# A two-layer encoder with attention, depthwise convolution and gated feed-forward blocks

A Trainium2 kernel in raw Bass, and a series of changes to it. Each change is traced through the code, then its result is given.

Weights stream through a ring of `RING` = 4 slots. ScalarE's `highs` forms the high half of each slot, VectorE (even slots) and GpSimd (odd slots) form the low half, and TensorE multiplies the halves and raises `w_used` once per slot, which frees the `w_hi` place for the slot four later. In the first mixer, ScalarE and VectorE handle keys, queries, softmax and heads while a 31-tap convolution over eight channel blocks runs between the weight steps. VectorE sums some blocks in `conv_acc`, and ScalarE products that GpSimd adds into `cv` form the others. Semaphores such as `tap_done`, `product_ready`, `pool_tap_done`, `t_read` and `pair_read` order the engines, and waits on an engine's own semaphores, such as `tap_done`, order its reads behind its own earlier writes.

## The inputs

The reference program's inputs, by name, type and shape:

~~~text
x: float32 [1, 256, 2048]
mix_norm_g: float32 [2, 2048]
ffn_norm_g: float32 [2, 2048]
hy_w_in: float32 [1, 2048, 3328]
hy_w_out: float32 [1, 2048, 2048]
conv_dw_w: float32 [1, 31, 1024]
conv_dw_b: float32 [1, 1024]
conv_ln_g: float32 [1, 1024]
conv_ln_b: float32 [1, 1024]
q_norm_g: float32 [1, 64]
k_norm_g: float32 [1, 64]
attn_sinks: float32 [1, 16]
sc_w_in: float32 [1, 2048, 6144]
sc_conv_w: float32 [1, 3, 2048]
sc_w_out: float32 [1, 2048, 2048]
ffn_w_gate: float32 [2, 2048, 5632]
ffn_w_up: float32 [2, 2048, 5632]
ffn_w_down: float32 [2, 5632, 2048]
~~~

## The kernel

This version passes the check below. Parts that the changes do not touch are left out, as marked.

~~~python
from contextlib import ExitStack
import concourse.bass as bass
from concourse import mybir
F32 = mybir.dt.float32
F32R = mybir.dt.float32r
ALU = mybir.AluOpType
ACT = mybir.ActivationFunctionType
AX_X = mybir.AxisListType.X
P = 128
NB = 512
RING = 4
SLOT_K = 2
HB = NB // 2
HALF_K = 2 * SLOT_K
PRODUCTS = 8
RMS_EPS = 1e-6
LN_EPS = 1e-5
def ds(start, size):
    return bass.ds(start, size)
class Plan:
    def __init__(self):
        self.slots = 0
        self.pair_uses = [0, 0, 0]
        self.jobs = {}
        self.groups = {}
        self.bank_uses = [0, 0]
        self.highs = {}
        self.lows = {}
    def job(self, name, pair, k_tiles, adds=False, slot_k=SLOT_K):
        if adds:
            self.pair_uses[pair] -= 1
        self.jobs[name] = (self.slots, pair, self.pair_uses[pair])
        self.slots += k_tiles // slot_k
        self.pair_uses[pair] += 1
    def group(self, name, high=False, low=False):
        n = len(self.groups)
        self.groups[name] = (n, n % 2, self.bank_uses[n % 2])
        self.bank_uses[n % 2] += 1
        if high:
            self.split(name, low)
    def split(self, name, low=True):
        self.highs[name] = len(self.highs)
        if low:
            self.lows[name] = len(self.lows)
def encoder_kernel(nc, x_in, w_in, w_out, sc_in, sc_out, w_gate, w_up, w_down, cols_in, tables_in, out):
    SEQ, D = x_in.shape
    FF = w_gate.shape[2]
    DEPTH = w_gate.shape[0]
    TT = SEQ // P
    KD = D // P
    KF = FF // P
    NJ = D // NB
    NF = FF // NB
    BK = NB // P
    CHUNK, HD, HQ, HKV = 64, 64, 16, 2
    GQ = HQ // HKV
    AW = HQ * HD
    CC = D - AW
    KC = CC // P
    TAPS = 31
    PAD = TAPS - 1
    KVW = HKV * HD
    assert TT == 2 and DEPTH == 2 and KVW == P and 2 * KVW == HB and CC == 2 * NB and AW == 2 * NB
    SD = KD // SLOT_K
    SN = KD // HALF_K
    SF = KF // SLOT_K
    SH = SD // 2
    MIXG, FFNG = 0, DEPTH * KD
    DWW = FFNG + DEPTH * KD
    DWB = DWW + KC * TAPS
    LNG = DWB + KC
    LNB = LNG + KC
    SCW = LNB + KC
    QG = SCW + 3 * KD
    KG = QG + HD
    SINK = KG + HD
    NCOLS = SINK + HQ
# ... lines 78 to 91 left out
    OUT_ORDER = ((0, 0), (0, 1), (1, 0), (1, 1), (0, 2), (1, 2), (0, 3), (1, 3))
    for g, nb in OUT_ORDER:
        plan.job(("attn_out", g, nb), nb % 2, KC // 2, adds=(g == 1))
    P_GROUPS = (2, 4, 2, 4)
    P_BEFORE = (0, 2, 6, 8)
    def plan_queries(g):
        for t in range(TT):
            plan.group(("qT", g, t))
    def plan_scores(hh):
        for r in range(4):
            plan.group(("sc", hh, r))
    def plan_probs(hh):
        for r in range(P_GROUPS[hh]):
            plan.group(("p", hh, r))
    def plan_heads(g):
        for t in range(TT):
            plan.group(("o", g, t), high=True)
# ... lines 109 to 150 left out
    JOB, GROUP, HIGH, LOW, SLOTS = plan.jobs, plan.groups, plan.highs, plan.lows, plan.slots
    assert SLOTS % RING == 0
    assert all(JOB[("gate", la, 0)][0] % RING == 0 for la in range(DEPTH)) and JOB[("cg", 0)][0] % RING == 0
    with ExitStack() as ctx:
        def sb(name, shape, dt=F32, stack=ctx):
            return stack.enter_context(nc.sbuf_tensor(name, shape, dt))
        def sem(name):
            return ctx.enter_context(nc.semaphore(name))
# ... lines 159 to 178 left out
        with ExitStack() as early:
            mT_hi = sb("mT_hi", [P, KD, SEQ], F32R, early)
            mT_lo = sb("mT_lo", [P, KD, SEQ], F32R, early)
            uT = sb("uT", [P, KC, PAD + SEQ], F32, early)
            cv = sb("cv", [P, KC, SEQ], F32, early)
            products = sb("products", [P, PRODUCTS, SEQ], F32, early)
            qT = sb("qT", [P, GQ, SEQ], F32, early)
            kT = sb("kT", [P, HKV, SEQ], F32, early)
            kv_tok = sb("kv_tok", [P, TT, 2 * KVW], F32, early)
            k_twice = sb("k_twice", [P, TT, HKV, 2, HD], F32, early)
            q_tok = sb("q_tok", [P, TT, AW], F32, early)
            scores = [sb("scores0", [P, GQ, P], F32, early), sb("scores1", [P, GQ, SEQ], F32, early)]
            ln_v = sb("ln_v", [P, SEQ], F32, early)
            ones = sb("ones", [P, P], F32, early)
            k_gain = sb("k_gain", [P, HD], F32, early)
            qk_ms = [sb(f"qk_ms{n}", [P, TT, HKV if n == 0 else GQ], F32, early) for n in range(3)]
            qk_r = [sb(f"qk_r{n}", [P, TT, HKV if n == 0 else GQ], F32, early) for n in range(3)]
            qk_t = [sb(f"qk_t{n}", [P, TT, HKV if n == 0 else GQ], F32, early) for n in range(3)]
            top = sb("top", [P, TT, GQ], F32, early)
            neg_top = sb("neg_top", [P, TT, GQ], F32, early)
            sink_d = sb("sink_d", [P, TT, GQ], F32, early)
            sink_e = sb("sink_e", [P, TT, GQ], F32, early)
            den = sb("den", [P, TT, GQ], F32, early)
            rden = sb("rden", [P, TT, GQ], F32, early)
        with ExitStack() as late:
            yT_hi = sb("yT_hi", [P, KF, SEQ], F32R, late)
            yT_lo = sb("yT_lo", [P, KF, SEQ], F32R, late)
        with ExitStack() as late:
            zT_hi = sb("zT_hi", [P, KD, SEQ], F32R, late)
            zT_lo = sb("zT_lo", [P, KD, SEQ], F32R, late)
            bg_tok = sb("bg_tok", [P, TT, NB], F32, late)
            cT = sb("cT", [P, BK, 2 + SEQ], F32, late)
            zc = sb("zc", [P, BK, SEQ], F32, late)
        ln_sq = q_tok[:, :, :].rearrange("p t (c k) -> p (t c) k", k=SEQ)
        probs = scaled[:, :, :, :].rearrange("p t k n -> p t (k n)")
        q_sq = mixed[:, :, :]
        ln_r, ln_t = junk[:, 0:SEQ], junk[:, SEQ:2 * SEQ]
        LATE_JOBS = [(name, h) for h in range(2) for name in ("g1", "a1")]
        pool_taps = [(c, k) for k in range(TAPS) for c in (0, 1)] + [(4, k) for k in range(TAPS)]
        dve_taps = [(c, k) for k in range(TAPS) for c in (2, 3)]
        U0_TAPS = len(dve_taps)
        dve_taps += [(5, k) for k in range(TAPS)]
        U1_TAPS = len(dve_taps)
        dve_taps += [(c, k) for k in range(TAPS) for c in (6, 7)]
        ALL_TAPS = len(dve_taps)
        acc_place = {2: 0, 3: 1, 5: 0, 6: 1, 7: 0}
        FIRST_TAP, SECOND_TAPS = JOB["kv"][0] + 5, JOB[("g1", 0)][0] + 13
        def products_by(s):
            first = max(0, min(2 * (s - FIRST_TAP + 1), 2 * TAPS))
            return first + max(0, min(3 * (s - SECOND_TAPS + 1) // 2, TAPS))
        def pool_adds(n):
            return sum(k > 0 for _, k in pool_taps[:n + 1])
        pairs = [[ctx.enter_context(nc.psum_tensor(f"pair{p}_{t}", [P, NB], F32)) for t in range(TT)]
                 for p in range(3)]
        tbank = [ctx.enter_context(nc.psum_tensor(f"tbank{b}", [P, NB], F32)) for b in range(2)]
        conv_acc = pairs[2][0]
        heads_acc = pairs[2][1]
        x_loaded = [sem(f"x_loaded{b}") for b in range(NJ)]
        cols_loaded = sem("cols_loaded")
        tables_loaded = sem("tables_loaded")
        w_loaded = [sem(f"w_loaded{r}") for r in range(RING)]
        w_hi_ready = sem("w_hi_ready")
        w_lo_even = sem("w_lo_even")
        w_lo_odd = sem("w_lo_odd")
# ... lines 243 to 274 left out
        stored = sem("stored")
        def col(c, n=1):
            return cols[:, c:c + n]
        def tok(t):
            return slice(t * P, (t + 1) * P)
        def blk(b):
            return slice(b * NB, (b + 1) * NB)
        def bank4(b):
            return tbank[b][:, :].rearrange("p (k n) -> p k n", n=P)
        block = ctx.enter_context(nc.Block())
        @block.sync
        def _(sp):
            def place_free(s, per=0, rep=0):
                if s >= RING:
                    sp.wait_ge(w_lo_odd if s % 2 else w_lo_even, (s - RING) // 2 + 1 + (per // 2) * rep)
            def load_slot(s, source, cols_n=NB):
                r = s % RING
                sp.dma_start(w_raw[:, r, :, 0:cols_n], source).then_inc(w_loaded[r], 16)
# ... lines 293 to 347 left out
                             xs[:, :, blk(nb)]).then_inc(stored, 16)
            sp.wait_ge(stored, 16 * NJ)
        @block.gpsimd
        def _(pool):
            nc.gpsimd.memset(ones[:, :], 1.0 / CC).then_inc(ones_ready, 1)
            def low(s, place):
                pool.wait_ge(w_hi_ready, s + 1)
                nc.gpsimd.tensor_tensor(w_lo[:, place, :, :], w_raw[:, place, :, :],
                                        w_hi[:, place, :, :].bitcast(F32), ALU.subtract).then_inc(w_lo_odd, 1)
            def add_taps(a, b):
                for n in range(a, min(b, len(pool_taps))):
                    c, k = pool_taps[n]
                    if k == 0:
                        continue
                    pool.wait_ge(product_ready, n + 1)
                    if k > 1:
                        pool.wait_ge(pool_tap_done, pool_adds(pool_taps.index((c, k - 1))))
                    nc.gpsimd.tensor_tensor(cv[:, c, :], products[:, n % PRODUCTS, :], cv[:, c, :],
                                            ALU.add).then_inc(pool_tap_done, 1)
            first_ffn = JOB[("gate", 0, 0)][0]
            for s in range(1, first_ffn, 2):
                low(s, s % RING)
                add_taps(products_by(s - 2), products_by(s))
            with pool.Fori(first_ffn // RING, SLOTS // RING) as i:
                for r in range(1, RING, 2):
                    low(RING * i + r, r)
        @block.tensor
        def _(pe):
            def slots(job, q0, q1, hi, lo, k0=0, per=0, rep=0, pair_per=0, n=NB, last=None, adds=False):
                s0, pair, uses = JOB[job]
                last = q1 if last is None else last
                if q0 == 0 and not adds and (uses or pair_per):
                    pe.wait_ge(pair_read[pair], uses + pair_per * rep)
                for q in range(q0, q1):
                    s = s0 + q
                    r = s % RING
                    pe.wait_ge(w_lo_odd if s % 2 else w_lo_even, s // 2 + 1 + (per // 2) * rep)
                    for kk in range(SLOT_K):
                        k = k0 + SLOT_K * q + kk
                        first, end = (q == 0 and kk == 0 and not adds), (q == last - 1 and kk == SLOT_K - 1)
                        for t in range(TT):
# ... lines 389 to 391 left out
                            mm = nc.tensor.matmul(o, lo[:, k, tok(t)], w_hi[:, r, kk, 0:n], start=False, stop=end)
                    mm.then_inc(w_used, 1)
            def narrow(job, q0, q1):
                s0, pair, uses = JOB[job]
                if q0 == 0:
                    pe.wait_ge(pair_read[pair], uses)
                for q in range(q0, q1):
                    s = s0 + q
                    r = s % RING
                    pe.wait_ge(w_lo_odd if s % 2 else w_lo_even, s // 2 + 1)
                    for kk in range(HALF_K):
                        k = HALF_K * q + kk
                        at, c = kk // 2, slice(kk % 2 * HB, (kk % 2 + 1) * HB)
                        for t in range(TT):
# ... lines 406 to 408 left out
                            mm = nc.tensor.matmul(o, xT_lo[:, k, tok(t)], w_hi[:, r, at, c], start=False,
                                                  stop=(k == KD - 1))
                    mm.then_inc(w_used, 1)
            def bank_free(group, per=0, rep=0):
                _, b, uses = GROUP[group]
                if uses:
                    pe.wait_ge(t_read[b], uses + per * rep)
                return b
            def transposes(group, sources, per=0, rep=0):
                b = bank_free(group, per, rep)
                for n, source in enumerate(sources):
                    mm = nc.tensor.transpose(tbank[b][:, n * P:(n + 1) * P], source, ident)
                mm.then_inc(t_ready, 1)
            def x_transposes(norm, b):
                for t in range(TT):
                    transposes(("x", norm, b, t),
                               [xs[:, t, b * NB + k * P:b * NB + (k + 1) * P] for k in range(BK)])
            def x_split(norm, b):
                pe.wait_ge(lo_ready, LOW[("x", norm, b, TT - 1)] + 1)
            def read_out(job, per=0, rep=0):
                _, pair, uses = JOB[job]
                pe.wait_ge(pair_read[pair], uses + 1 + per * rep)
            def block_transposes(name, source, per=0, rep=0):
                for t in range(TT):
                    transposes(name + (t,), [source[:, t, k * P:(k + 1) * P] for k in range(BK)], per, rep)
            pe.wait_ge(tables_loaded, 16)
            def x_arrived(b):
                pe.wait_ge(x_loaded[b], 16)
                x_transposes(0, b)
            x_arrived(0)
            x_arrived(1)
            def keys_of(t):
                return P if t == 0 else SEQ
            def query_transposes(g):
                pe.wait_ge(qk_normed, 2 + g)
                for t in range(TT):
                    transposes(("qT", g, t), [q_tok[:, t, (4 * g + j) * P:(4 * g + j + 1) * P] for j in range(4)])
# ... lines 446 to 483 left out
            def heads_transposes(g):
                for t in range(TT):
                    pe.wait_ge(o_ready, 2 * g + t + 1)
                    transposes(("o", g, t), [q_tok[:, t, (4 * g + k) * P:(4 * g + k + 1) * P] for k in range(4)])
            for b in range(NJ):
# ... lines 489 to 497 left out
            slots("q0", 0, 6, xT_hi, xT_lo, last=SD)
            pe.wait_ge(qk_normed, 1)
            transposes("kT", [k_twice[:, t, g, :, :].rearrange("p w d -> p (w d)")
                              for g in range(HKV) for t in range(TT)])
# ... lines 502 to 510 left out
            def late(q0, q1):
                for q in range(q0, q1):
                    narrow(LATE_JOBS[q // SN], q % SN, q % SN + 1)
            def u1_transposes(h):
                read_out(("a1", h))
                transposes(("u1", h), [mixed[:, t, h * HB + k * P:h * HB + (k + 1) * P]
                                       for k in range(BK // 2) for t in range(TT)])
# ... lines 518 to 547 left out
            late(15, 16)
            def attn_out(n, q0, q1):
                g, nb = OUT_ORDER[n]
                slots(("attn_out", g, nb), q0, q1, mT_hi, mT_lo, k0=KC + KC // 2 * g, last=2 if g else SD,
                      adds=(g == 1))
            def heads_split(g):
                for t in range(TT):
                    _, b, uses = GROUP[("o", g, t)]
                    pe.wait_ge(t_read[b], uses + 1)
            heads_split(0)
            value_products(3, 0, 2)
            prob_transposes(3, 2, 4)
            attn_out(0, 0, 1)
            u1_transposes(1)
            value_products(3, 2, 4)
            attn_out(0, 1, 2)
            attn_out(1, 0, 1)
            heads_transposes(1)
            attn_out(1, 1, 2)
            heads_split(1)
            for n in range(2, len(OUT_ORDER)):
                attn_out(n, 0, 2)
            pe.wait_ge(ones_ready, 1)
            b = bank_free("mean")
            for c in range(KC):
                if (c, TAPS - 1) in dve_taps:
                    pe.wait_ge(tap_done, dve_taps.index((c, TAPS - 1)) + 1)
                else:
                    pe.wait_ge(pool_tap_done, pool_adds(pool_taps.index((c, TAPS - 1))))
                mm = nc.tensor.matmul(tbank[b][:, 0:SEQ], ones[:, :], cv[:, c, :], start=(c == 0), stop=(c == KC - 1))
            mm.then_inc(t_ready, 1)
            b = bank_free("var")
            for c in range(KC):
                if c % 2 == 0:
                    pe.wait_ge(ln_sq_ready, c // 2 + 1)
                mm = nc.tensor.matmul(tbank[b][:, 0:SEQ], ones[:, :], ln_sq[:, c, :], start=(c == 0), stop=(c == KC - 1))
            mm.then_inc(t_ready, 1)
            for nb in range(NJ):
                job = ("conv_out", nb)
                if nb == 0:
                    for q in range(SH):
                        pe.wait_ge(lo_ready, LOW[("ln", q)] + 1)
                        slots(job, q, q + 1, mT_hi, mT_lo, last=SH)
                else:
                    slots(job, 0, 2, mT_hi, mT_lo, last=SH)
                    read_out(("conv_out", nb - 1))
                    x_transposes(1, nb - 1)
                    slots(job, 2, SH, mT_hi, mT_lo)
            def first_block(job, norm, last_out, last=SD):
                for b in range(2):
                    x_split(norm, b)
# ... lines 599 to 605 left out
            def ffn(layer, norm, last_out, norm_after):
# ... lines 607 to 615 left out
                for nb in range(NJ):
# ... lines 617 to 625 left out
                    if nb == 0:
                        for t in range(TT):
                            _, b, uses = GROUP[("y", layer, NF - 1, t)]
                            pe.wait_ge(t_read[b], uses + 1)
                    slots(job, SF - 2, SF, yT_hi, yT_lo)
            ffn(0, 1, ("conv_out", NJ - 1), 2)
# ... lines 632 to 648 left out
            for nb in range(NJ):
                job = ("sc_out", nb)
                if nb == 0:
                    pe.wait_ge(lo_ready, LOW[("z", NJ - 2, TT - 1)] + 1)
                slots(job, 0, 4, zT_hi, zT_lo, last=SD)
                if nb == 0:
                    read_out(("bg", NJ - 1))
                    block_transposes(("z", NJ - 1), bg_tok)
                    slots(job, 4, 6, zT_hi, zT_lo, last=SD)
                    pe.wait_ge(lo_ready, LOW[("z", NJ - 1, TT - 1)] + 1)
                    slots(job, 6, SD, zT_hi, zT_lo)
                else:
# ... lines 661 to 665 left out
        def _(act):
            steps = [0]
            def link(ins):
                steps[0] += 1
                ins.then_inc(act_step, 1)
                act.wait_ge(act_step, steps[0])
            def highs(s_from, s_to, per=0, rep=0):
                for s in range(s_from, min(s_to, SLOTS)):
                    r = s % RING
                    act.wait_ge(w_loaded[r], 16 * (s // RING + 1) + (16 * per // RING) * rep)
                    if s >= RING:
                        act.wait_ge(w_used, s - RING + 1 + per * rep)
                    nc.scalar.activation(w_hi[:, r, :, :], w_raw[:, r, :, :], ACT.Copy).then_inc(w_hi_ready, 1)
            def job_done(job, per=0, rep=0, slots=SD):
                s0, pair, _ = JOB[job]
                act.wait_ge(w_used, s0 + slots + per * rep)
                return pair
            def high_of_scaled(name, dest, k, t, per=0, rep=0, bank_per=0, scaled_t=None):
                _, b, uses = GROUP[name]
                act.wait_ge(t_read[b], uses + 1 + bank_per * rep)
                nc.scalar.activation(dest[:, k, tok(t)], scaled[:, t, :, :], ACT.Copy).then_inc(hi_ready, 1)
            def x_highs(norm, b):
                for t in range(TT):
                    high_of_scaled(("x", norm, b, t), xT_hi, slice(BK * b, BK * (b + 1)), t)
            def high_of_group(name, dest, k, t, per=0, rep=0):
                n, b, _ = GROUP[name]
                act.wait_ge(t_ready, n + 1 + per * rep)
                nc.scalar.activation(dest[:, k, tok(t)], bank4(b), ACT.Copy).then_inc(hi_ready, 1)
            def copy_group(name, dest):
                n, b, _ = GROUP[name]
                act.wait_ge(t_ready, n + 1)
                src = tbank[b][:, :]
                if len(dest.shape) == 3:
                    src = src.rearrange("p (k n) -> p k n", n=dest.shape[2])
                nc.scalar.activation(dest, src, ACT.Copy).then_inc(t_read[b], 1)
            def x_squares(b):
                for t in range(TT):
                    link(nc.scalar.activation(junk[:, :], xs[:, t, blk(b)], ACT.Square,
                                              accum_out=sumsq[:, t, b:b + 1]))
                if b == NJ - 1:
                    nc.scalar.activation(junk[:, :], xs[:, 0, blk(b)], ACT.Copy).then_inc(sumsq_ready, 1)
            def norm_root(norm):
                act.wait_ge(meansq_ready, norm + 1)
                nc.scalar.activation(root[:, :], meansq[:, :], ACT.Sqrt).then_inc(root_ready, 1)
            def read_narrow(job, func, dest):
                pair = job_done(job, slots=SN)
                for t in range(TT):
                    ins = nc.scalar.activation(dest[:, t, :], pairs[pair][t][:, 0:HB], func, scale=rstd[:, t:t + 1])
                ins.then_inc(pair_read[pair], 1)
            def read_pair(job, func, dest, width=NB, per=0, rep=0):
                pair = job_done(job, per, rep)
                for t in range(TT):
                    ins = nc.scalar.activation(dest[:, t, 0:width], pairs[pair][t][:, 0:width], func,
                                               scale=rstd[:, t:t + 1])
                ins.then_inc(pair_read[pair], 1)
# ... lines 721 to 726 left out
                x_squares(b)
            norm_root(0)
            def read_by_other(job):
                _, pair, uses = JOB[job]
                act.wait_ge(pair_read[pair], uses + 1)
            def tap_products(a, b):
                for n in range(a, min(b, len(pool_taps))):
                    c, k = pool_taps[n]
                    u, w = uT[:, c, k:k + SEQ], col(DWW + c * TAPS + k)
                    if k == 0:
                        nc.scalar.activation(cv[:, c, :], u, ACT.Identity, bias=col(DWB + c),
                                             scale=w).then_inc(product_ready, 1)
                        continue
                    if n >= PRODUCTS and pool_adds(n - PRODUCTS):
                        act.wait_ge(pool_tap_done, pool_adds(n - PRODUCTS))
                    nc.scalar.activation(products[:, n % PRODUCTS, :], u, ACT.Copy, scale=w).then_inc(product_ready, 1)
            def highs_and_taps(s_from, s_to):
                for s in range(s_from, s_to):
                    highs(s, s + 1)
                    tap_products(products_by(s - 1), products_by(s))
            def root_of(n):
                act.wait_ge(qk_ms_ready, n + 1)
                nc.scalar.activation(qk_r[n][:, :, :], qk_ms[n][:, :, :], ACT.Sqrt).then_inc(qk_root_ready, 1)
            def query_squares(g):
                part = q_tok[:, :, g * NB:(g + 1) * NB]
                _, pair, uses = JOB[f"q{g}"]
                act.wait_ge(pair_read[pair], uses + 1)
                nc.scalar.activation(q_sq, part, ACT.Square).then_inc(q_sq_ready, 1)
            def exps(hh):
                t = hh % 2
                keys = P if t == 0 else SEQ
                act.wait_ge(top_ready, hh + 1)
                for j in range(GQ):
                    s = scores[t][:, j, 0:keys]
                    nc.scalar.activation(s, s, ACT.Exp, bias=neg_top[:, t, j:j + 1], accum_out=den[:, t, j:j + 1])
                nc.scalar.activation(sink_e[:, t, :], sink_d[:, t, :], ACT.Exp).then_inc(p_ready, 1)
            def prob_copies(hh, r0, r1):
                for r in range(r0, r1):
                    n = P_BEFORE[hh] + r
                    if n >= 2:
                        act.wait_ge(pv_done, n - 1)
                    copy_group(("p", hh, r), probs[:, n % 2, :])
            def heads_highs(g):
                for t in range(TT):
                    high_of_group(("o", g, t), mT_hi, slice(KC + 4 * g, KC + 4 * g + 4), t)
            def query_copies(g):
                for t in range(TT):
                    copy_group(("qT", g, t), qT[:, 4 * g:4 * g + 4, tok(t)])
# ... lines 775 to 779 left out
            def u1_copy(h):
                c = BK + h * (BK // 2)
                copy_group(("u1", h), uT[:, c:c + BK // 2, PAD:PAD + SEQ])
                _, b, uses = GROUP[("u1", h)]
                act.wait_ge(t_read[b], uses + 1)
# ... lines 785 to 816 left out
            highs_and_taps(z0 + 7, z0 + 8)
            prob_copies(1, 0, 2)
            highs_and_taps(z0 + 8, z0 + 9)
            prob_copies(1, 2, 4)
            highs_and_taps(z0 + 9, z0 + 10)
            query_copies(1)
            highs_and_taps(z0 + 10, z0 + 12)
            heads_highs(0)
            highs_and_taps(z0 + 12, z0 + 13)
            u1_copy(0)
            exps(2)
            highs_and_taps(z0 + 13, z0 + 15)
            exps(3)
            prob_copies(2, 0, 2)
            highs_and_taps(z0 + 15, z0 + 17)
            read_narrow(("g1", 1), ACT.Sigmoid, gated[:, :, HB:NB])
            highs_and_taps(z0 + 17, z0 + 18)
            prob_copies(3, 0, 2)
            highs_and_taps(z0 + 18, ao0 + 3)
            prob_copies(3, 2, 4)
            highs_and_taps(ao0 + 3, ao0 + 4)
            u1_copy(1)
            highs_and_taps(ao0 + 4, ao0 + 6)
            heads_highs(1)
            highs_and_taps(ao0 + 6, co0 + 3)
            s0 = co0
            act.wait_ge(meansq_ready, 1)
            nc.scalar.activation(idle[:, :], meansq[:, :], ACT.Sqrt).then_inc(act_step, 1)
            for q in range(KC // 2):
                act.wait_ge(cv_centered, q + 1)
                nc.scalar.activation(ln_sq[:, 2 * q:2 * q + 2, :], cv[:, 2 * q:2 * q + 2, :],
                                     ACT.Square).then_inc(ln_sq_ready, 1)
            act.wait_ge(ln_v_ready, 1)
            nc.scalar.activation(ln_r[:, :], ln_v[:, :], ACT.Sqrt).then_inc(ln_root_ready, 1)
            steps[0] += 1
            act.wait_ge(act_step, steps[0])
            link(nc.scalar.activation(idle[:, :], meansq[:, :], ACT.Silu))
            highs(s0 + 3, s0 + 4)
            for q in range(KC // 2):
# ... lines 856 to 861 left out
                nc.scalar.activation(mT_hi[:, 2 * q:2 * q + 2, :], cv[:, 2 * q:2 * q + 2, :],
                                     ACT.Copy).then_inc(hi_ready, 1)
            at = s0 + 4
            for nb in range(1, NJ):
# ... lines 866 to 904 left out
            def mixer_block(rep, from_c):
# ... lines 906 to 912 left out
                for t in range(TT):
                    n, b, _ = GROUP[("c", 0, t)]
                    act.wait_ge(t_ready, n + 1 + 2 * TT * rep)
                    nc.scalar.activation(cT[:, :, 2 + t * P:2 + (t + 1) * P], bank4(b),
                                         ACT.Copy).then_inc(t_read[b], 1)
# ... lines 918 to 947 left out
        def _(dve):
            steps = [0]
            def link(ins):
                steps[0] += 1
                ins.then_inc(dve_step, 1)
                dve.wait_ge(dve_step, steps[0])
# ... lines 954 to 959 left out
            def gain(norm, b):
                base = (MIXG if norm % 2 == 0 else FFNG) + (norm // 2) * KD
                return col(base + BK * b, BK).unsqueeze(2).to_broadcast([P, BK, P])
            def x_split(norm, b):
                for t in range(TT):
                    n, bank, _ = GROUP[("x", norm, b, t)]
                    dve.wait_ge(t_ready, n + 1)
                    if LOW[("x", norm, b, t)] >= TT:
                        dve.wait_ge(lo_ready, LOW[("x", norm, b, t)] - TT + 1)
# ... lines 969 to 975 left out
            def low_of_group(name, hi, lo, k, t, per=0, rep=0, bank_per=0):
                _, b, _ = GROUP[name]
                dve.wait_ge(hi_ready, HIGH[name] + 1 + per * rep)
                nc.vector.tensor_tensor(lo[:, k, tok(t)], bank4(b), hi[:, k, tok(t)].bitcast(F32),
                                        ALU.subtract).then_inc(t_read[b], 1)
            def newton_root(value, r, tmp):
                link(nc.vector.reciprocal(r, r))
                link(nc.vector.tensor_tensor(tmp, r, r, ALU.mult))
                link(nc.vector.scalar_tensor_tensor(tmp, tmp, -0.5, value, ALU.mult, ALU.mult))
            def newton_step(dest, r, tmp):
                return nc.vector.scalar_tensor_tensor(dest, tmp, 1.5, r, ALU.add, ALU.mult)
            def norm_stats(norm):
                dve.wait_ge(sumsq_ready, norm + 1)
                link(nc.vector.reduce_sum(meansq[:, :], sumsq[:, :, :], AX_X))
                nc.vector.tensor_scalar(meansq[:, :], meansq[:, :], 1.0 / D, RMS_EPS, ALU.mult,
                                        ALU.add).then_inc(meansq_ready, 1)
                dve.wait_ge(root_ready, norm + 1)
                newton_root(meansq[:, :], root[:, :], newton[:, :])
# ... lines 994 to 1002 left out
            def multiply_narrow(h):
                s0, pair, _ = JOB[("a1", h)]
                dve.wait_ge(w_used, s0 + SN)
                c = slice(h * HB, (h + 1) * HB)
                for t in range(TT):
                    ins = nc.vector.scalar_tensor_tensor(mixed[:, t, c], pairs[pair][t][:, 0:HB], rstd[:, t:t + 1],
                                                         gated[:, t, c], ALU.mult, ALU.mult)
                ins.then_inc(pair_read[pair], 1)
            def add_pair(job, nb, slots):
                s0, pair, _ = JOB[job]
                dve.wait_ge(w_used, s0 + slots)
                for t in range(TT):
                    ins = nc.vector.tensor_tensor(xs[:, t, blk(nb)], pairs[pair][t][:, :], xs[:, t, blk(nb)], ALU.add)
                ins.then_inc(pair_read[pair], 1)
            before = {step: n for n, step in enumerate(dve_taps)}
            def conv_taps(a, b):
                b = min(b, len(dve_taps))
                for n in range(a, b):
                    c, k = dve_taps[n]
                    w = col(DWW + c * TAPS + k)
                    place = acc_place[c]
                    acc = conv_acc[:, place * SEQ:(place + 1) * SEQ]
                    u = uT[:, c, k:k + SEQ]
                    if k == 0:
                        if n >= 2:
                            dve.wait_ge(tap_done, n)
                        nc.vector.tensor_scalar(acc, u, w, col(DWB + c), ALU.mult, ALU.add).then_inc(tap_done, 1)
                    else:
                        dve.wait_ge(tap_done, before[(c, k - 1)] + 1)
                        dest = cv[:, c, :] if k == TAPS - 1 else acc
                        nc.vector.scalar_tensor_tensor(dest, u, w, acc, ALU.mult, ALU.add).then_inc(tap_done, 1)
                return b
            link(nc.vector.memset(uT[:, :, 0:PAD], 0.0))
            nc.vector.memset(junk[:, 0:2], 0.0).then_inc(pad_ready, 1)
            dve.wait_ge(cols_loaded, 16)
            lows(0, 1)
# ... lines 1039 to 1042 left out
            def read_by_other(job):
                _, pair, uses = JOB[job]
                dve.wait_ge(pair_read[pair], uses + 1)
            def heads_of(x):
                return x.rearrange("p (h d) -> p h d", d=HD)
            def inverse_roots(n):
                ms, r, tmp = (x[n][:, :, :] for x in (qk_ms, qk_r, qk_t))
                dve.wait_ge(qk_root_ready, n + 1)
                newton_root(ms, r, tmp)
                link(newton_step(r, r, tmp))
            def mean_squares(n):
                ms = qk_ms[n][:, :, :]
                nc.vector.tensor_scalar(ms, ms, 1.0 / HD, RMS_EPS, ALU.mult, ALU.add).then_inc(qk_ms_ready, 1)
            keys = kv_tok[:, :, 0:KVW].rearrange("p t (h d) -> p t h d", d=HD)
            def key_sums():
# ... lines 1058 to 1088 left out
            def score_rows(hh):
                g, t = hh // 2, hh % 2
                keys = P if t == 0 else SEQ
                if hh >= 2:
                    dve.wait_ge(t_ready, GROUP[("p", hh - 2, P_GROUPS[hh - 2] - 1)][0] + 1)
                for r in range(4):
                    n, b, _ = GROUP[("sc", hh, r)]
                    dve.wait_ge(t_ready, n + 1)
                    for m in range(2):
                        j = 2 * (2 * (r // 2) + m) + r % 2
                        slope = 2.0 ** (-8.0 * (g * GQ + j + 1) / HQ)
                        ins = nc.vector.scalar_tensor_tensor(scores[t][:, j, 0:keys], dist[t], -slope,
                                                             tbank[b][:, m * SEQ:m * SEQ + keys], ALU.mult, ALU.add)
                    ins.then_inc(t_read[b], 1)
                for r in range(2, 4):
                    _, b, uses = GROUP[("sc", hh, r)]
                    dve.wait_ge(t_read[b], uses + 1)
                sink = col(SINK + g * GQ, GQ)
                link(nc.vector.reduce_max(top[:, t, :], scores[t][:, :, 0:keys], AX_X))
                link(nc.vector.tensor_tensor(top[:, t, :], top[:, t, :], sink, ALU.max))
                link(nc.vector.tensor_scalar(neg_top[:, t, :], top[:, t, :], -1.0, None, ALU.mult))
                nc.vector.tensor_tensor(sink_d[:, t, :], sink, neg_top[:, t, :], ALU.add).then_inc(top_ready, 1)
            def heads_out(hh):
                g, t = hh // 2, hh % 2
                dve.wait_ge(p_ready, hh + 1)
                link(nc.vector.tensor_tensor(rden[:, t, :], den[:, t, :], sink_e[:, t, :], ALU.add))
                link(nc.vector.reciprocal(rden[:, t, :], rden[:, t, :]))
                dve.wait_ge(pv_done, P_BEFORE[hh] + P_GROUPS[hh])
                nc.vector.tensor_tensor(heads_of(q_tok[:, t, g * NB:(g + 1) * NB]), heads_of(heads_acc[:, :]),
                                        rden[:, t, :].unsqueeze(2).to_broadcast([P, GQ, HD]),
                                        ALU.mult).then_inc(o_ready, 1)
            def heads_lows(g):
                for t in range(TT):
                    low_of_group(("o", g, t), mT_hi, mT_lo, slice(KC + 4 * g, KC + 4 * g + 4), t)
            def lows_and_taps(s_from, s_to, taps, each, end):
                for s in range(s_from + s_from % 2, s_to, 2):
                    lows(s, s + 1)
                    taps = conv_taps(taps, min(taps + each, end))
                return taps
            kv0, q00, q10, z0 = (JOB[n][0] for n in ("kv", "q0", "q1", ("g1", 0)))
            ao0 = JOB[("attn_out", 0, 0)][0]
            def u_copied(*names):
                for name in names:
                    _, b, uses = GROUP[name]
                    dve.wait_ge(t_read[b], uses + 1)
# ... lines 1134 to 1153 left out
            query_norms(1)
            taps = lows_and_taps(z0 + 8, z0 + 11, taps, 4, U0_TAPS)
            heads_out(1)
            read_by_other(("g1", 0))
            multiply_narrow(0)
            taps = lows_and_taps(z0 + 11, z0 + 12, taps, 4, U0_TAPS)
            score_rows(2)
            taps = lows_and_taps(z0 + 12, z0 + 13, taps, 4, U0_TAPS)
            heads_lows(0)
            score_rows(3)
            conv_taps(taps, U0_TAPS)
            u_copied(("u1", 0))
            taps = lows_and_taps(z0 + 13, z0 + 17, U0_TAPS, 8, U1_TAPS)
            heads_out(2)
            taps = lows_and_taps(z0 + 17, ao0 + 3, taps, 8, U1_TAPS)
            multiply_narrow(1)
            taps = lows_and_taps(ao0 + 3, ao0 + 5, taps, 7, U1_TAPS)
            heads_out(3)
            conv_taps(taps, U1_TAPS)
            u_copied(("u1", 1))
            taps = lows_and_taps(ao0 + 5, ao0 + 7, U1_TAPS, 0, ALL_TAPS)
            heads_lows(1)
            taps = lows_and_taps(ao0 + 7, ao0 + 10, taps, 12, ALL_TAPS)
            add_pair(("attn_out", 1, 0), 0, 2)
            taps = lows_and_taps(ao0 + 10, ao0 + 12, taps, 10, ALL_TAPS)
            add_pair(("attn_out", 1, 1), 1, 2)
            taps = lows_and_taps(ao0 + 12, ao0 + 16, taps, 11, ALL_TAPS)
            add_pair(("attn_out", 1, 2), 2, 2)
            taps = lows_and_taps(ao0 + 16, ao0 + 20, taps, 11, ALL_TAPS)
            conv_taps(taps, ALL_TAPS)
            n, b, _ = GROUP["mean"]
            dve.wait_ge(tap_done, len(dve_taps))
            dve.wait_ge(pool_tap_done, pool_adds(len(pool_taps) - 1))
            dve.wait_ge(t_ready, n + 1)
            for q in range(KC // 2):
                part = cv[:, 2 * q:2 * q + 2, :]
                nc.vector.tensor_tensor(part, part, tbank[b][:, 0:SEQ].unsqueeze(1).to_broadcast([P, 2, SEQ]),
                                        ALU.subtract).then_inc(cv_centered, 1)
            add_pair(("attn_out", 1, 3), 3, 2)
            dve.wait_ge(cv_centered, KC // 2)
            nc.vector.memset(junk[:, 0:2], 0.0).then_inc(t_read[b], 1)
            n, b2, _ = GROUP["var"]
            dve.wait_ge(t_ready, n + 1)
            nc.vector.tensor_scalar(ln_v[:, :], tbank[b2][:, 0:SEQ], LN_EPS, None, ALU.add).then_inc(t_read[b2], 1)
            dve.wait_ge(t_read[b2], GROUP["var"][2] + 1)
            nc.vector.memset(junk[:, 2:4], 0.0).then_inc(ln_v_ready, 1)
            dve.wait_ge(ln_root_ready, 1)
            newton_root(ln_v[:, :], ln_r[:, :], ln_t[:, :])
            link(newton_step(ln_r[:, :], ln_r[:, :], ln_t[:, :]))
            for q in range(KC // 2):
                part = cv[:, 2 * q:2 * q + 2, :]
                nc.vector.tensor_tensor(part, part, ln_r[:, :].unsqueeze(1).to_broadcast([P, 2, SEQ]),
                                        ALU.mult).then_inc(ln_scaled, 1)
            for q in range(KC // 2):
                dve.wait_ge(hi_ready, HIGH[("ln", q)] + 1)
                nc.vector.tensor_tensor(mT_lo[:, 2 * q:2 * q + 2, :], cv[:, 2 * q:2 * q + 2, :],
                                        mT_hi[:, 2 * q:2 * q + 2, :].bitcast(F32), ALU.subtract).then_inc(lo_ready, 1)
            s0 = JOB[("conv_out", 0)][0]
            at = s0 + 4
            for nb in range(NJ):
                done = s0 + SH * (nb + 1)
                lows(at, done + 3)
                add_pair(("conv_out", nb), nb, SH)
                at = done + 3
                if nb < NJ - 1:
                    lows(at, done + 5)
                    at = done + 5
                    x_split(1, nb)
            def first_block(s0, at, norm):
                lows(at, s0 + 7)
                x_split(norm, NJ - 1)
                norm_stats(norm)
                return s0 + 7
# ... lines 1227 to 1257 left out
            def gate_block(j, rep, k):
                for t in range(TT):
                    n, b, _ = GROUP[("z", j, t)]
                    dve.wait_ge(t_ready, n + 1 + 2 * TT * rep)
                    nc.vector.tensor_tensor(scaled[:, t, :, :], bank4(b), zc[:, :, tok(t)],
                                            ALU.mult).then_inc(t_read[b], 1)
# ... lines 1264 to 1309 left out
    def feature_major(a):
        a = np.asarray(a)
        lead, feats = a.shape[:-1], a.shape[-1]
        return a.reshape(-1, feats // 128, 128)
    def plain(a):
        a = feature_major(a)
        return a.transpose(2, 0, 1).reshape(128, -1)
    def taps(a):
        a = feature_major(a)
        return a.transpose(2, 1, 0).reshape(128, -1)
    def shared(a):
        return np.broadcast_to(np.asarray(a).reshape(1, -1), (128, np.asarray(a).size))
# ... lines 1322 to 1333 left out
def kernel(**inputs):
# ... lines 1335 to 1346 left out
    args = [nc.dram_tensor(name, a.shape, mb.dt.from_np(a.dtype), kind="ExternalInput").ap()
            for name, a in arrays.items()]
    shape = v["x"].shape
    out = nc.dram_tensor("out_y", shape[1:], mb.dt.float32, kind="ExternalOutput").ap()
# ... lines 1351 to 1354 left out
~~~

## The check

Each version is built for the chip and then run in the instruction-level simulator with its race detector on. The run must end, and the outputs must be finite and agree with the reference within bounds. A version can fail by a data race (a PSUM bank conflict among them), a semaphore race, a deadlock, NaN or inf, wrong values, a read of memory that it has not written, or a refusal by the build. The simulator fills memory that was never written with NaN and refuses most reads of bytes that still belong to an earlier tile.

## Change 1, to the kernel above

~~~diff
--- before.py
+++ after.py
@@ -1171,15 +1171,16 @@
             heads_out(3)
             conv_taps(taps, U1_TAPS)
             u_copied(("u1", 1))
-            taps = lows_and_taps(ao0 + 5, ao0 + 7, U1_TAPS, 0, ALL_TAPS)
+            taps = lows_and_taps(ao0 + 5, ao0 + 7, U1_TAPS, 7, ALL_TAPS)
             heads_lows(1)
-            taps = lows_and_taps(ao0 + 7, ao0 + 10, taps, 12, ALL_TAPS)
+            taps = lows_and_taps(ao0 + 7, ao0 + 10, taps, 9, ALL_TAPS)
             add_pair(("attn_out", 1, 0), 0, 2)
             taps = lows_and_taps(ao0 + 10, ao0 + 12, taps, 10, ALL_TAPS)
             add_pair(("attn_out", 1, 1), 1, 2)
-            taps = lows_and_taps(ao0 + 12, ao0 + 16, taps, 11, ALL_TAPS)
+            taps = lows_and_taps(ao0 + 12, ao0 + 16, taps, 10, ALL_TAPS)
             add_pair(("attn_out", 1, 2), 2, 2)
-            taps = lows_and_taps(ao0 + 16, ao0 + 20, taps, 11, ALL_TAPS)
+            taps = lows_and_taps(ao0 + 16, ao0 + 20, taps, 10, ALL_TAPS)
+            add_pair(("attn_out", 1, 3), 3, 2)
             conv_taps(taps, ALL_TAPS)
             n, b, _ = GROUP["mean"]
             dve.wait_ge(tap_done, len(dve_taps))
@@ -1189,7 +1190,6 @@
                 part = cv[:, 2 * q:2 * q + 2, :]
                 nc.vector.tensor_tensor(part, part, tbank[b][:, 0:SEQ].unsqueeze(1).to_broadcast([P, 2, SEQ]),
                                         ALU.subtract).then_inc(cv_centered, 1)
-            add_pair(("attn_out", 1, 3), 3, 2)
             dve.wait_ge(cv_centered, KC // 2)
             nc.vector.memset(junk[:, 0:2], 0.0).then_inc(t_read[b], 1)
             n, b2, _ = GROUP["var"]
~~~

The change spreads the last `dve_taps` more evenly, starting them before `heads_lows(1)`, and moves the `add_pair` of `("attn_out", 1, 3)` ahead of the wait for the mean. Two things are to be checked: whether `uT` and the `conv_acc` places are ready for the taps issued before `heads_lows(1)`, and whether the `w_used` count that the moved `add_pair` awaits can be reached at that point.

`u_copied(("u1", 1))` stands ahead of the seven early taps and waits for ScalarE's `u1_copy(1)`, which writes `uT` channels 6 and 7. `acc_place` gives channel 6 place 1 and channel 7 place 0, which channel 5 used up to entry 92. Entries 93 and 94 have `k == 0` and wait for `tap_done` of 93 and 94, so every earlier tap has finished. Later taps wait for their own predecessor. Only taps raise `tap_done`, so this batch cannot hold up `heads_lows(1)`.

The batches are 7 + 9 + 10 + 20 and up to 20, which covers the 62 taps left. Job `("attn_out", 1, 3)` starts at slot `ao0 + 14`, so the moved call awaits `w_used` of `ao0 + 16`. TensorE issues all of `range(2, len(OUT_ORDER))` ahead of its mean waits, so its waits for taps do not hold these slots. Their even low halves, up to `ao0 + 14`, are issued earlier, and job `("attn_out", 0, 3)` needs `pair_read[1]` from the earlier `add_pair(("attn_out", 1, 1), 1, 2)`. The old call is removed, so the sum enters `xs` once.

Verdict: it passes the check.

Result: the version passed the check.

## Change 2, to the kernel above

~~~diff
--- before.py
+++ after.py
@@ -214,20 +214,25 @@
         q_sq = mixed[:, :, :]
         ln_r, ln_t = junk[:, 0:SEQ], junk[:, SEQ:2 * SEQ]
         LATE_JOBS = [(name, h) for h in range(2) for name in ("g1", "a1")]
+        SHARE = 20
         pool_taps = [(c, k) for k in range(TAPS) for c in (0, 1)] + [(4, k) for k in range(TAPS)]
+        pool_taps += [(KC - 1, k) for k in range(SHARE, TAPS)]
         dve_taps = [(c, k) for k in range(TAPS) for c in (2, 3)]
         U0_TAPS = len(dve_taps)
         dve_taps += [(5, k) for k in range(TAPS)]
         U1_TAPS = len(dve_taps)
-        dve_taps += [(c, k) for k in range(TAPS) for c in (6, 7)]
+        dve_taps += [(c, k) for k in range(SHARE) for c in (6, 7)] + [(6, k) for k in range(SHARE, TAPS)]
+        dve_taps += [(KC - 1, TAPS)]
         ALL_TAPS = len(dve_taps)
         acc_place = {2: 0, 3: 1, 5: 0, 6: 1, 7: 0}
         FIRST_TAP, SECOND_TAPS = JOB["kv"][0] + 5, JOB[("g1", 0)][0] + 13
         def products_by(s):
             first = max(0, min(2 * (s - FIRST_TAP + 1), 2 * TAPS))
-            return first + max(0, min(3 * (s - SECOND_TAPS + 1) // 2, TAPS))
+            return first + max(0, min(2 * (s - SECOND_TAPS + 1), len(pool_taps) - 2 * TAPS))
+        def starts_sum(c, k):
+            return k == (SHARE if c == KC - 1 else 0)
         def pool_adds(n):
-            return sum(k > 0 for _, k in pool_taps[:n + 1])
+            return sum(not starts_sum(*step) for step in pool_taps[:n + 1])
         pairs = [[ctx.enter_context(nc.psum_tensor(f"pair{p}_{t}", [P, NB], F32)) for t in range(TT)]
                  for p in range(3)]
         tbank = [ctx.enter_context(nc.psum_tensor(f"tbank{b}", [P, NB], F32)) for b in range(2)]
@@ -357,10 +362,10 @@
             def add_taps(a, b):
                 for n in range(a, min(b, len(pool_taps))):
                     c, k = pool_taps[n]
-                    if k == 0:
+                    if starts_sum(c, k):
                         continue
                     pool.wait_ge(product_ready, n + 1)
-                    if k > 1:
+                    if not starts_sum(c, k - 1):
                         pool.wait_ge(pool_tap_done, pool_adds(pool_taps.index((c, k - 1))))
                     nc.gpsimd.tensor_tensor(cv[:, c, :], products[:, n % PRODUCTS, :], cv[:, c, :],
                                             ALU.add).then_inc(pool_tap_done, 1)
@@ -565,23 +570,30 @@
             heads_transposes(1)
             attn_out(1, 1, 2)
             heads_split(1)
-            for n in range(2, len(OUT_ORDER)):
+            def channel_means():
+                pe.wait_ge(ones_ready, 1)
+                b = bank_free("mean")
+                for c in range(KC):
+                    last = (c, TAPS if c == KC - 1 else TAPS - 1)
+                    if last in dve_taps:
+                        pe.wait_ge(tap_done, dve_taps.index(last) + 1)
+                    else:
+                        pe.wait_ge(pool_tap_done, pool_adds(pool_taps.index((c, TAPS - 1))))
+                    mm = nc.tensor.matmul(tbank[b][:, 0:SEQ], ones[:, :], cv[:, c, :], start=(c == 0), stop=(c == KC - 1))
+                mm.then_inc(t_ready, 1)
+            def channel_variances():
+                b = bank_free("var")
+                for c in range(KC):
+                    if c % 2 == 0:
+                        pe.wait_ge(ln_sq_ready, c // 2 + 1)
+                    mm = nc.tensor.matmul(tbank[b][:, 0:SEQ], ones[:, :], ln_sq[:, c, :], start=(c == 0), stop=(c == KC - 1))
+                mm.then_inc(t_ready, 1)
+            for n in range(2, 7):
                 attn_out(n, 0, 2)
-            pe.wait_ge(ones_ready, 1)
-            b = bank_free("mean")
-            for c in range(KC):
-                if (c, TAPS - 1) in dve_taps:
-                    pe.wait_ge(tap_done, dve_taps.index((c, TAPS - 1)) + 1)
-                else:
-                    pe.wait_ge(pool_tap_done, pool_adds(pool_taps.index((c, TAPS - 1))))
-                mm = nc.tensor.matmul(tbank[b][:, 0:SEQ], ones[:, :], cv[:, c, :], start=(c == 0), stop=(c == KC - 1))
-            mm.then_inc(t_ready, 1)
-            b = bank_free("var")
-            for c in range(KC):
-                if c % 2 == 0:
-                    pe.wait_ge(ln_sq_ready, c // 2 + 1)
-                mm = nc.tensor.matmul(tbank[b][:, 0:SEQ], ones[:, :], ln_sq[:, c, :], start=(c == 0), stop=(c == KC - 1))
-            mm.then_inc(t_ready, 1)
+            channel_means()
+            attn_out(7, 0, 1)
+            channel_variances()
+            attn_out(7, 1, 2)
             for nb in range(NJ):
                 job = ("conv_out", nb)
                 if nb == 0:
@@ -1019,9 +1031,14 @@
                 b = min(b, len(dve_taps))
                 for n in range(a, b):
                     c, k = dve_taps[n]
-                    w = col(DWW + c * TAPS + k)
                     place = acc_place[c]
                     acc = conv_acc[:, place * SEQ:(place + 1) * SEQ]
+                    if k == TAPS:
+                        dve.wait_ge(tap_done, before[(c, SHARE - 1)] + 1)
+                        dve.wait_ge(pool_tap_done, pool_adds(len(pool_taps) - 1))
+                        nc.vector.tensor_tensor(cv[:, c, :], acc, cv[:, c, :], ALU.add).then_inc(tap_done, 1)
+                        continue
+                    w = col(DWW + c * TAPS + k)
                     u = uT[:, c, k:k + SEQ]
                     if k == 0:
                         if n >= 2:
@@ -1173,7 +1190,8 @@
             u_copied(("u1", 1))
             taps = lows_and_taps(ao0 + 5, ao0 + 7, U1_TAPS, 0, ALL_TAPS)
             heads_lows(1)
-            taps = lows_and_taps(ao0 + 7, ao0 + 10, taps, 12, ALL_TAPS)
+            taps = conv_taps(taps, taps + 10)
+            taps = lows_and_taps(ao0 + 7, ao0 + 10, taps, 10, ALL_TAPS)
             add_pair(("attn_out", 1, 0), 0, 2)
             taps = lows_and_taps(ao0 + 10, ao0 + 12, taps, 10, ALL_TAPS)
             add_pair(("attn_out", 1, 1), 1, 2)
@@ -1189,7 +1207,6 @@
                 part = cv[:, 2 * q:2 * q + 2, :]
                 nc.vector.tensor_tensor(part, part, tbank[b][:, 0:SEQ].unsqueeze(1).to_broadcast([P, 2, SEQ]),
                                         ALU.subtract).then_inc(cv_centered, 1)
-            add_pair(("attn_out", 1, 3), 3, 2)
             dve.wait_ge(cv_centered, KC // 2)
             nc.vector.memset(junk[:, 0:2], 0.0).then_inc(t_read[b], 1)
             n, b2, _ = GROUP["var"]
@@ -1204,6 +1221,7 @@
                 part = cv[:, 2 * q:2 * q + 2, :]
                 nc.vector.tensor_tensor(part, part, ln_r[:, :].unsqueeze(1).to_broadcast([P, 2, SEQ]),
                                         ALU.mult).then_inc(ln_scaled, 1)
+            add_pair(("attn_out", 1, 3), 3, 2)
             for q in range(KC // 2):
                 dve.wait_ge(hi_ready, HIGH[("ln", q)] + 1)
                 nc.vector.tensor_tensor(mT_lo[:, 2 * q:2 * q + 2, :], cv[:, 2 * q:2 * q + 2, :],
~~~

The change gives channel `KC - 1`'s taps from `SHARE` on to ScalarE and GpSimd, joins both partial sums on VectorE, and runs the mean and variance matmuls around the last `attn_out` job. Two things are to be checked: whether `cv[:, KC - 1, :]` is written before `add_taps` first adds to it, and whether every `channel_means` wait can be met before `attn_out(7, 0, 1)` raises `w_used`.

`pool_taps` now ends with (7, 20) to (7, 30), entries 93 to 103. In `tap_products` only `k == 0` writes `cv`, so for entry 93 ScalarE writes `products[:, 5, :]`. GpSimd skips entry 93 at `if starts_sum(c, k):`. At entry 94 it waits for `product_ready` of 95, takes no `pool_tap_done` wait because `starts_sum(7, 20)` is true, and reads `cv[:, 7, :]` as an operand. VectorE keeps channel 7 in `conv_acc` through k = 19. Its first write of `cv[:, 7, :]` is the joining step, which waits for `pool_tap_done` of 100, behind these adds. So entry 94 reads bytes that nothing has written.

The `channel_means` counts themselves close. VectorE issues 10 + 10 + 10 + 22 = 52 taps, up to entry 144, by slot `ao0 + 14`. The last products follow `highs` of slot `ao0 + 17`, which needs `w_used` of `ao0 + 14`, ahead of `attn_out(7, 0, 1)`.

A second fault is that the product of tap 20 is never added. The unwritten read comes first, since values are compared at the end.

Verdict: it reads memory that it has not written, or goes out of bounds.

Result: the version read memory that it had not written, or went out of bounds.

~~~text
RuntimeError: Attempt to read data for sbuf tensor cv (id: 27) accessed memory that's uninitialized
~~~

## Change 3, to the kernel above

~~~diff
--- before.py
+++ after.py
@@ -214,20 +214,25 @@
         q_sq = mixed[:, :, :]
         ln_r, ln_t = junk[:, 0:SEQ], junk[:, SEQ:2 * SEQ]
         LATE_JOBS = [(name, h) for h in range(2) for name in ("g1", "a1")]
+        SHARE = 20
         pool_taps = [(c, k) for k in range(TAPS) for c in (0, 1)] + [(4, k) for k in range(TAPS)]
+        pool_taps += [(KC - 1, k) for k in range(SHARE, TAPS)]
         dve_taps = [(c, k) for k in range(TAPS) for c in (2, 3)]
         U0_TAPS = len(dve_taps)
         dve_taps += [(5, k) for k in range(TAPS)]
         U1_TAPS = len(dve_taps)
-        dve_taps += [(c, k) for k in range(TAPS) for c in (6, 7)]
+        dve_taps += [(c, k) for k in range(SHARE) for c in (6, 7)] + [(6, k) for k in range(SHARE, TAPS)]
+        dve_taps += [(KC - 1, TAPS)]
         ALL_TAPS = len(dve_taps)
         acc_place = {2: 0, 3: 1, 5: 0, 6: 1, 7: 0}
         FIRST_TAP, SECOND_TAPS = JOB["kv"][0] + 5, JOB[("g1", 0)][0] + 13
         def products_by(s):
             first = max(0, min(2 * (s - FIRST_TAP + 1), 2 * TAPS))
-            return first + max(0, min(3 * (s - SECOND_TAPS + 1) // 2, TAPS))
+            return first + max(0, min(2 * (s - SECOND_TAPS + 1), len(pool_taps) - 2 * TAPS))
+        def starts_sum(c, k):
+            return k == (SHARE if c == KC - 1 else 0)
         def pool_adds(n):
-            return sum(k > 0 for _, k in pool_taps[:n + 1])
+            return sum(not starts_sum(*step) for step in pool_taps[:n + 1])
         pairs = [[ctx.enter_context(nc.psum_tensor(f"pair{p}_{t}", [P, NB], F32)) for t in range(TT)]
                  for p in range(3)]
         tbank = [ctx.enter_context(nc.psum_tensor(f"tbank{b}", [P, NB], F32)) for b in range(2)]
@@ -357,10 +362,10 @@
             def add_taps(a, b):
                 for n in range(a, min(b, len(pool_taps))):
                     c, k = pool_taps[n]
-                    if k == 0:
+                    if starts_sum(c, k):
                         continue
                     pool.wait_ge(product_ready, n + 1)
-                    if k > 1:
+                    if not starts_sum(c, k - 1):
                         pool.wait_ge(pool_tap_done, pool_adds(pool_taps.index((c, k - 1))))
                     nc.gpsimd.tensor_tensor(cv[:, c, :], products[:, n % PRODUCTS, :], cv[:, c, :],
                                             ALU.add).then_inc(pool_tap_done, 1)
@@ -565,23 +570,30 @@
             heads_transposes(1)
             attn_out(1, 1, 2)
             heads_split(1)
-            for n in range(2, len(OUT_ORDER)):
+            def channel_means():
+                pe.wait_ge(ones_ready, 1)
+                b = bank_free("mean")
+                for c in range(KC):
+                    last = (c, TAPS if c == KC - 1 else TAPS - 1)
+                    if last in dve_taps:
+                        pe.wait_ge(tap_done, dve_taps.index(last) + 1)
+                    else:
+                        pe.wait_ge(pool_tap_done, pool_adds(pool_taps.index((c, TAPS - 1))))
+                    mm = nc.tensor.matmul(tbank[b][:, 0:SEQ], ones[:, :], cv[:, c, :], start=(c == 0), stop=(c == KC - 1))
+                mm.then_inc(t_ready, 1)
+            def channel_variances():
+                b = bank_free("var")
+                for c in range(KC):
+                    if c % 2 == 0:
+                        pe.wait_ge(ln_sq_ready, c // 2 + 1)
+                    mm = nc.tensor.matmul(tbank[b][:, 0:SEQ], ones[:, :], ln_sq[:, c, :], start=(c == 0), stop=(c == KC - 1))
+                mm.then_inc(t_ready, 1)
+            for n in range(2, 7):
                 attn_out(n, 0, 2)
-            pe.wait_ge(ones_ready, 1)
-            b = bank_free("mean")
-            for c in range(KC):
-                if (c, TAPS - 1) in dve_taps:
-                    pe.wait_ge(tap_done, dve_taps.index((c, TAPS - 1)) + 1)
-                else:
-                    pe.wait_ge(pool_tap_done, pool_adds(pool_taps.index((c, TAPS - 1))))
-                mm = nc.tensor.matmul(tbank[b][:, 0:SEQ], ones[:, :], cv[:, c, :], start=(c == 0), stop=(c == KC - 1))
-            mm.then_inc(t_ready, 1)
-            b = bank_free("var")
-            for c in range(KC):
-                if c % 2 == 0:
-                    pe.wait_ge(ln_sq_ready, c // 2 + 1)
-                mm = nc.tensor.matmul(tbank[b][:, 0:SEQ], ones[:, :], ln_sq[:, c, :], start=(c == 0), stop=(c == KC - 1))
-            mm.then_inc(t_ready, 1)
+            channel_means()
+            attn_out(7, 0, 1)
+            channel_variances()
+            attn_out(7, 1, 2)
             for nb in range(NJ):
                 job = ("conv_out", nb)
                 if nb == 0:
@@ -736,6 +748,9 @@
                     if k == 0:
                         nc.scalar.activation(cv[:, c, :], u, ACT.Identity, bias=col(DWB + c),
                                              scale=w).then_inc(product_ready, 1)
+                        continue
+                    if starts_sum(c, k):
+                        nc.scalar.activation(cv[:, c, :], u, ACT.Copy, scale=w).then_inc(product_ready, 1)
                         continue
                     if n >= PRODUCTS and pool_adds(n - PRODUCTS):
                         act.wait_ge(pool_tap_done, pool_adds(n - PRODUCTS))
@@ -1019,9 +1034,14 @@
                 b = min(b, len(dve_taps))
                 for n in range(a, b):
                     c, k = dve_taps[n]
-                    w = col(DWW + c * TAPS + k)
                     place = acc_place[c]
                     acc = conv_acc[:, place * SEQ:(place + 1) * SEQ]
+                    if k == TAPS:
+                        dve.wait_ge(tap_done, before[(c, SHARE - 1)] + 1)
+                        dve.wait_ge(pool_tap_done, pool_adds(len(pool_taps) - 1))
+                        nc.vector.tensor_tensor(cv[:, c, :], acc, cv[:, c, :], ALU.add).then_inc(tap_done, 1)
+                        continue
+                    w = col(DWW + c * TAPS + k)
                     u = uT[:, c, k:k + SEQ]
                     if k == 0:
                         if n >= 2:
@@ -1173,7 +1193,8 @@
             u_copied(("u1", 1))
             taps = lows_and_taps(ao0 + 5, ao0 + 7, U1_TAPS, 0, ALL_TAPS)
             heads_lows(1)
-            taps = lows_and_taps(ao0 + 7, ao0 + 10, taps, 12, ALL_TAPS)
+            taps = conv_taps(taps, taps + 10)
+            taps = lows_and_taps(ao0 + 7, ao0 + 10, taps, 10, ALL_TAPS)
             add_pair(("attn_out", 1, 0), 0, 2)
             taps = lows_and_taps(ao0 + 10, ao0 + 12, taps, 10, ALL_TAPS)
             add_pair(("attn_out", 1, 1), 1, 2)
~~~

The change splits channel `KC - 1`'s taps at `SHARE` between VectorE and the ScalarE–GpSimd path, joins the sums, and runs the mean and variance around the last `attn_out` job. Two things are to be checked: whether `cv[:, KC - 1, :]` is started, added to and joined in an order that semaphores enforce, and whether `add_pair` for `("attn_out", 1, 3)` can pass with `attn_out(7, 1, 2)` behind `channel_variances`.

ScalarE starts `cv[:, 7, :]` at entry 93 of `pool_taps`, (7, 20), with `ACT.Copy`, and raises `product_ready`. GpSimd's first add, entry 94, waits for `product_ready` of 95, and the nine after it each wait for the add before. `pool_adds(103)` is 104 - 4 = 100. VectorE's `k == TAPS` step waits for `tap_done` of 133, which covers (7, 19), and for that 100, then joins `acc` and `cv[:, 7, :]`. It raises `tap_done` to 145, the count `channel_means` awaits, so all four stages are ordered.

All taps, 10 + 10 + 10 + 22, are issued by slot `ao0 + 14`, and the last products need only `w_used` of `ao0 + 14`. So `channel_means` passes, and `attn_out(7, 0, 1)` lifts `w_used` to `ao0 + 15` for `highs` of `ao0 + 18`. ScalarE then squares what `cv_centered` announces, and VectorE raises all four counts ahead of `add_pair`. The variance group is the next group after the mean's, and groups take banks by `n % 2`, so it has the other bank and needs no `t_read` of the mean. `channel_variances` ends, `attn_out(7, 1, 2)` brings `w_used` to `ao0 + 16`, and `add_pair` passes.

Verdict: it passes the check.

Result: the version passed the check.

## Change 4, on top of change 3

~~~diff
--- before.py
+++ after.py
@@ -221,8 +221,7 @@
         U0_TAPS = len(dve_taps)
         dve_taps += [(5, k) for k in range(TAPS)]
         U1_TAPS = len(dve_taps)
-        dve_taps += [(c, k) for k in range(SHARE) for c in (6, 7)] + [(6, k) for k in range(SHARE, TAPS)]
-        dve_taps += [(KC - 1, TAPS)]
+        dve_taps += [(c, k) for k in range(TAPS) for c in (6, 7)]
         ALL_TAPS = len(dve_taps)
         acc_place = {2: 0, 3: 1, 5: 0, 6: 1, 7: 0}
         FIRST_TAP, SECOND_TAPS = JOB["kv"][0] + 5, JOB[("g1", 0)][0] + 13
@@ -1210,7 +1209,6 @@
                 part = cv[:, 2 * q:2 * q + 2, :]
                 nc.vector.tensor_tensor(part, part, tbank[b][:, 0:SEQ].unsqueeze(1).to_broadcast([P, 2, SEQ]),
                                         ALU.subtract).then_inc(cv_centered, 1)
-            add_pair(("attn_out", 1, 3), 3, 2)
             dve.wait_ge(cv_centered, KC // 2)
             nc.vector.memset(junk[:, 0:2], 0.0).then_inc(t_read[b], 1)
             n, b2, _ = GROUP["var"]
@@ -1225,6 +1223,7 @@
                 part = cv[:, 2 * q:2 * q + 2, :]
                 nc.vector.tensor_tensor(part, part, ln_r[:, :].unsqueeze(1).to_broadcast([P, 2, SEQ]),
                                         ALU.mult).then_inc(ln_scaled, 1)
+            add_pair(("attn_out", 1, 3), 3, 2)
             for q in range(KC // 2):
                 dve.wait_ge(hi_ready, HIGH[("ln", q)] + 1)
                 nc.vector.tensor_tensor(mT_lo[:, 2 * q:2 * q + 2, :], cv[:, 2 * q:2 * q + 2, :],
~~~

The change makes `dve_taps` list all `TAPS` of channels 6 and 7 without the joining step, and moves `add_pair` of `("attn_out", 1, 3)` behind the `ln_scaled` multiplies. Two things are to be checked: whether all writes of `cv[:, KC - 1, :]` are ordered and leave each tap counted once, and whether the taps `channel_means` awaits are issued before `lows` needs a slot held behind it.

ScalarE still starts `cv[:, 7, :]` at entry 93 of `pool_taps`, and GpSimd still adds entries 94 to 103 there, raising `pool_tap_done` from 90 to 100. `dve_taps` now carries channel 7 to k = 30, entry 154, where `dest = cv[:, c, :] if k == TAPS - 1 else acc` makes VectorE write `cv[:, 7, :]` too. That tap waits for `tap_done` of 153, which only VectorE raises. Ahead of it, `lows` of slot `ao0 + 16` follows ScalarE products up to entry 99, whose wait is `pool_adds(91)` = 89. VectorE's own wait for 100 stands behind all taps. The write of `cv[:, 7, :]` is unordered against GpSimd's adds, and an add landing after it counts a tap twice.

The issue order holds. Batches of 10 + 10 + 10 + 22 + 10 finish right after slot `ao0 + 16`, which needs `w_used` of `ao0 + 13`, ahead of `channel_means`.

A second fault is that (7, 31) is not in `dve_taps`, so TensorE's channel 7 read never waits for entry 154. Its channel 6 wait reaches only `tap_done` of 154, so that read is unordered too.

Verdict: it fails with a data race.

Result: the version failed with a data race.

~~~text
RaceCondition: Single-core race (core 0)
WRITE(cv) without proper synchronization with prior op WRITE(cv) which is Pool instruction #141, but this WRITE is only synchronized with Pool instructions through #127.
Prior Instruction I-1376 :  PL TensorTensor wait:S[pool_tap_done]>=99 out=[dt.float32@cv_set+1792:[[2048, 128], [1, 256]]] in=[dt.float32@products_set+1792:[[2048, 128], [1, 256]], dt.float32@cv_set+1792:[[2048, 128], [1, 256]]] op=AluOpType.add  update:S[pool_tap_done]++1
[cut]
~~~

## Change 5, on top of change 3

~~~diff
--- before.py
+++ after.py
@@ -1193,8 +1193,7 @@
             u_copied(("u1", 1))
             taps = lows_and_taps(ao0 + 5, ao0 + 7, U1_TAPS, 0, ALL_TAPS)
             heads_lows(1)
-            taps = conv_taps(taps, taps + 10)
-            taps = lows_and_taps(ao0 + 7, ao0 + 10, taps, 10, ALL_TAPS)
+            taps = lows_and_taps(ao0 + 7, ao0 + 10, taps, 12, ALL_TAPS)
             add_pair(("attn_out", 1, 0), 0, 2)
             taps = lows_and_taps(ao0 + 10, ao0 + 12, taps, 10, ALL_TAPS)
             add_pair(("attn_out", 1, 1), 1, 2)
@@ -1210,7 +1209,6 @@
                 part = cv[:, 2 * q:2 * q + 2, :]
                 nc.vector.tensor_tensor(part, part, tbank[b][:, 0:SEQ].unsqueeze(1).to_broadcast([P, 2, SEQ]),
                                         ALU.subtract).then_inc(cv_centered, 1)
-            add_pair(("attn_out", 1, 3), 3, 2)
             dve.wait_ge(cv_centered, KC // 2)
             nc.vector.memset(junk[:, 0:2], 0.0).then_inc(t_read[b], 1)
             n, b2, _ = GROUP["var"]
@@ -1225,6 +1223,7 @@
                 part = cv[:, 2 * q:2 * q + 2, :]
                 nc.vector.tensor_tensor(part, part, ln_r[:, :].unsqueeze(1).to_broadcast([P, 2, SEQ]),
                                         ALU.mult).then_inc(ln_scaled, 1)
+            add_pair(("attn_out", 1, 3), 3, 2)
             for q in range(KC // 2):
                 dve.wait_ge(hi_ready, HIGH[("ln", q)] + 1)
                 nc.vector.tensor_tensor(mT_lo[:, 2 * q:2 * q + 2, :], cv[:, 2 * q:2 * q + 2, :],
~~~

The change drops the separate `conv_taps` call after `heads_lows(1)`, raises the next batch to 12 taps, and moves `add_pair` of `("attn_out", 1, 3)` behind the `ln_scaled` multiplies. Two things are to be checked: whether `(KC - 1, TAPS)` is issued before a `lows` call whose slot waits behind `channel_means`, and whether the moved `add_pair` precedes everything that needs its `pair_read` or `xs` block.

From entry 93 the batches are 12, 10 and 22, which reach 137, and the last 8 follow `lows` of slot `ao0 + 16`. Entry 144, `(KC - 1, TAPS)`, is among them. That slot's `highs` needs `w_used` of `ao0 + 13`. The joining step needs `pool_tap_done` of 100, whose last products follow `highs` of `ao0 + 17` and so need `w_used` of `ao0 + 14`. Both counts come from slots `ao0 + 12` and `ao0 + 13`, the `n` = 6 pass of `attn_out`, ahead of `channel_means`. The first `lows` that needs `attn_out(7, 0, 1)` is slot `ao0 + 18`, behind every tap.

The moved `add_pair` awaits `w_used` of `ao0 + 16`, from `attn_out(7, 1, 2)`. Ahead of that, `channel_variances` needs four `ln_sq_ready` counts, which follow `cv_centered` counts VectorE raised earlier. Behind the call VectorE issues the `mT_lo` subtractions that raise `lo_ready`, and TensorE's first `conv_out` job waits for `LOW[("ln", q)] + 1`. So no `conv_out` product, and no later `add_pair` on block 3 of `xs`, precedes the moved sum or its `pair_read` count.

Verdict: it passes the check.

Result: the version passed the check.
